# A change to a kernel

A Trainium2 kernel in raw Bass. Each change is traced through the code before it is run; then its result is given, and at the end why.

## The inputs

From the reference program:

~~~python
D_MODEL = 1024
BATCH = 1
SEQ = 256
DEPTH = 1
GRID_W = 64
HEAD_DIM = 64
NA_HEADS = 8
NA_WIN_H = 8
NA_WIN_W = 16
GQA_HEADS = 8
GQA_KV_HEADS = 2
Q_BLOCK = 128
ROPE_THETA = 10000.0
PEER_HEADS = 8
PEER_NKEYS = 128
PEER_EXPERTS = PEER_NKEYS * PEER_NKEYS
PEER_QDIM = 256
PEER_HALF = PEER_QDIM // 2
PEER_TOPK = 16
PEER_CHUNK = 128
EPS = 1e-6
NA_WIDTH = NA_HEADS * HEAD_DIM
GQA_Q_WIDTH = GQA_HEADS * HEAD_DIM
GQA_KV_WIDTH = GQA_KV_HEADS * HEAD_DIM
IN_SPLITS = (NA_WIDTH, NA_WIDTH, NA_WIDTH, GQA_Q_WIDTH, GQA_KV_WIDTH, GQA_KV_WIDTH, D_MODEL, D_MODEL)
IN_WIDTH = sum(IN_SPLITS)
IN_SPLIT_POINTS = tuple(int(p) for p in np.cumsum(IN_SPLITS)[:-1])
GDN_HEADS = 4
GDN_DK = 128
GDN_DV = 128
HG_HEADS = 4
HG_DK = 128
HG_DV = 128
GDN_QK = GDN_HEADS * GDN_DK
GDN_V = GDN_HEADS * GDN_DV
HG_K = HG_HEADS * HG_DK
HG_V = HG_HEADS * HG_DV
D_MIX = GDN_V + HG_V
D_IN = 2 * GDN_QK + 2 * GDN_V + 2 * GDN_HEADS + 2 * HG_K + 2 * HG_V
CONV_K = 4
CHUNK = 64
N_EXPERTS = 64
def setup_inputs(seed=0):
    out = dict(first_inputs(seed))
    for name, value in second_inputs(seed + 1).items():
        if name != "x":
            out[name + "_2"] = value
    return out
def setup_inputs(seed=0):
    import zlib
    import numpy as np
    out = dict(_drawn_inputs(seed))
    spreads = {}
    factors = {'norm1_w_2': 3.744,
     'gdn_norm_w_2': 34.458,
     'hg_lb_2': 8.0,
     'hg_norm_w_2': 28.356,
     'final_norm_w_2': 8.798,
     'norm2_w_2': 8.0,
     'router_bias_2': 7.302}
    for name, (base, spread) in spreads.items():
        noise = np.random.default_rng([zlib.crc32(name.encode()), seed]).standard_normal(out[name].shape)
        drawn = base * np.exp(spread * noise) if base else spread * noise
        out[name] = jnp.asarray(drawn.astype(out[name].dtype))
    for name, factor in factors.items():
        out[name] = (out[name] * factor).astype(out[name].dtype)
    return out
~~~

## The kernel

This version passes the check below. Parts that the changes do not touch are left out, as marked.

~~~python
from contextlib import ExitStack
import numpy as np
import concourse.bass as bass
from concourse import mybir
F32 = mybir.dt.float32
U32 = mybir.dt.uint32
ALU = mybir.AluOpType
ACT = mybir.ActivationFunctionType
AX = mybir.AxisListType.X
P = 128
SLOT = 2048
NS = 8
NEG = -1e30
# ... lines 14 to 20 stand in the diff
        ("rb", 64), ("fin", 1024)]
def offsets(spec):
    at, out = 0, {}
    for name, n in spec:
        out[name] = (at, n)
        at += n
    return out, at
CO, CN = offsets(CONSTS)
VO, VN = offsets(VECS)
RO, RN = offsets(ROWS)
class Lane:
    def __init__(self, sem, strict):
        self.sem, self.strict, self.n, self.items, self.seen = sem, strict, 0, [], {}
    def wait(self, *toks):
        for sem, value in toks:
            if self.seen.get(id(sem), 0) < value:
                self.items.append((sem, value, None))
                self.seen[id(sem)] = value
    def last(self):
        return (self.sem, self.n)
    def do(self, fn, *toks):
        if self.strict and self.n:
            self.wait(self.last())
        self.wait(*toks)
        self.n += 1
        self.items.append((self.sem, 1, fn))
        return (self.sem, self.n)
    def free(self, fn, *toks):
        self.wait(*toks)
        self.n += 1
        self.items.append((self.sem, 1, fn))
        return (self.sem, self.n)
    def quiet(self, fn, *toks):
        self.wait(*toks)
        self.items.append((None, 0, fn))
# ... lines 56 to 64 stand in the diff
            else:
                fn(eng).then_inc(sem, value)
class Banks:
    def __init__(self, ps, which, readers):
        self.ps, self.which, self.readers, self.at = ps, which, readers, 0
    def take(self, lane):
        b = self.which[self.at % len(self.which)]
        self.at += 1
        lane.wait(*self.readers.get(b, []))
        self.readers[b] = []
        return b, self.ps[:, b, :]
class Stream:
    def __init__(self, ring, sems):
        self.ring, self.sems, self.units = ring, sems, []
    def next(self, src):
        n = len(self.units)
        cols = src.shape[-1]
        slot = n % NS
        self.units.append([src, cols, None])
# ... lines 84 to 91 stand in the diff
            lane.dma(self.ring[:, slot * SLOT:slot * SLOT + cols], src, self.sems[slot])
class Arena:
    def __init__(self, t, size):
        self.t, self.size, self.at, self.top = t, size, 0, 0
    def __call__(self, *shape, parts=P):
        n = int(np.prod(shape))
        v = self.t[0:parts, self.at:self.at + n]
        self.at += n
        self.top = max(self.top, self.at)
        assert self.at <= self.size, (self.at, self.size)
        if len(shape) == 2:
            v = v.rearrange("p (a b) -> p a b", b=shape[1])
        elif len(shape) == 3:
            v = v.rearrange("p (a b c) -> p a b c", b=shape[1], c=shape[2])
        elif len(shape) == 4:
            v = v.rearrange("p (a b c d) -> p a b c d", b=shape[1], c=shape[2], d=shape[3])
        return v
def program(nc, I, out, dbg):
    ctx = ExitStack()
    with ctx:
        def sem(name):
            return ctx.enter_context(nc.semaphore(name))
        SIZE = 53200
# ... lines 115 to 120 stand in the diff
        A = Lane(sem("s_scalar"), True)
        G = Lane(sem("s_pool"), True)
# ... lines 123 to 129 stand in the diff
        HT = mem(8, 256)
        MOD = mem(6144)
        CST = mem(CN)
        VEC = mem(VN)
        SM = mem(256)
        base = mem.at
        def const(name):
            a, n = CO[name]
            return CST[:, a:a + n]
        def vec(name):
            a, n = VO[name]
            return VEC[:, a:a + n]
        ident, ones = const("ident"), const("ones")
        eps = const("eps")
        def row_load(name, dst, s, *toks):
            a, n = RO[name]
            A.dma(dst, I["rows"][0:1, a:a + n].to_broadcast([P, n]), s, *toks)
        A.dma(X, I["x"].rearrange("(t p) d -> p t d", p=P), s_x)
        A.dma(CST, I["consts"], s_const)
        A.dma(VEC, I["vecs"], s_vec)
        t_const, t_vec, t_x = (s_const, 16), (s_vec, 16), (s_x, 16)
        readers = {}
        rot = Banks(ps, list(range(8)), readers)
        def mm(o, lhsT, rhs, start, stop, *toks, inc=False):
            def fn(e):
                return e.matmul(o, lhsT, rhs, start=start, stop=stop)
            return T.free(fn, *toks) if inc else T.quiet(fn, *toks)
        def tr(o, in_, *toks, inc=False, n=P):
# ... lines 158 to 175 stand in the diff
            return A.do(lambda e: e.activation(o, a, f, bias=bias, scale=scale, accum_out=accum), *toks)
        def recip(o, a, *toks):
            return V.do(lambda e: e.reciprocal(o, a), *toks)
        def rsum(o, a, *toks):
            return V.do(lambda e: e.tensor_reduce(o, a, AX, ALU.add), *toks)
        def rmax(o, a, *toks):
            return V.do(lambda e: e.tensor_reduce(o, a, AX, ALU.max), *toks)
        def fence():
            toks = [x.last() for x in (T, V, A, G) if x.n]
            for x in (T, V, A, G):
                x.wait(*toks)
        def bc(a, shape):
            return a.to_broadcast(shape)
# ... lines 189 to 192 left out
        def turn(dst, src, evac, *toks):
            last = None
            for t in range(2):
                for q in range(2):
                    b, pb = rot.take(T)
                    for j in range(4):
                        c = 4 * q + j
                        tok = tr(pb[:, j * 128:(j + 1) * 128], src[:, t, c * 128:(c + 1) * 128], *toks, inc=j == 3)
                    last = evac(dst[:, 4 * q:4 * q + 4, t * 128:(t + 1) * 128],
                                pb.rearrange("p (j n) -> p j n", j=4), 4 * q, tok)
                    readers[b] = [last]
            return last
        def dump(name, ap_, *toks):
            if name in dbg:
# ... lines 207 to 209 left out
                for x in (T, V, A, G):
                    x.wait((s_dbg, 16 * dbg["n"]))
        mem.at = base
        SC = SM[:, 0:2]
        XN = mem(2, 1024)
        JK = mem(1024)
        T.wait(t_const)
        V.wait(t_const)
        A.wait(t_const)
# ... lines 219 to 222 left out
        def evac_n1(o, i, c, tok, g=n1):
            return tt(o, i, bc(g[:, c:c + 4].unsqueeze(2), [P, 4, 128]), ALU.mult, tok, t_vec)
        t_h = turn(HT, XN, evac_n1, tok)
        mem.at = base
        for x in (V, A, G, T):
            x.wait(T.last(), V.last(), A.last())
# ... lines 229 to 259 left out
        T.wait(t_h)
# ... lines 261 to 296 left out
        for t in range(2):
# ... lines 298 to 306 left out
            sin = const("sin")[:, t * 64:(t + 1) * 64].rearrange("p (a b c) -> p a b c", a=2, b=2)
            q4 = q.rearrange("p h (a b c) -> p h a b c", a=2, b=2)
            r4 = R1.rearrange("p h (a b c) -> p h a b c", a=2, b=2)
# ... lines 310 to 318 left out
            b2, pb2 = rot.take(T)
            for j in range(4):
                tr(pb[:, j * 128:(j + 1) * 128], R2[:, 2 * j:2 * j + 2, :].rearrange("p h d -> p (h d)"), tok)
            for j in range(2):
                t2 = tr(pb2[:, j * 128:(j + 1) * 128],
# ... lines 324 to 331 left out
        mem.at = mark2
# ... lines 333 to 344 left out
        def scores(i):
            kind, t, h = work[i]
            b, pb = rot6.take(T)
            lo = 64 * (h % 2)
# ... lines 349 to 356 left out
            if kind == 0:
                prev = [info[i - 2]["exp"]] if i >= 2 else []
# ... lines 359 to 362 left out
                src = s
            else:
                rmax(m, pb[:, 0:256], tok)
                src = pb[:, 0:256]
            tk = ts(m, m, -1.0, None, ALU.mult, None)
            prev = [info[i - 3]["tr"]] if i >= 3 else []
# ... lines 369 to 372 left out
        def turns(i):
# ... lines 374 to 377 left out
            prev = [info[i - 3]["pv"]] if i >= 3 else []
# ... lines 379 to 382 left out
        def values(i):
            kind, t, h = work[i]
# ... lines 385 to 392 left out
            if h == 7:
# ... lines 394 to 398 left out
                b, p2 = rot6.take(T)
# ... lines 400 to 403 left out
                V.wait(tok)
# ... lines 405 to 414 left out
        TM = mem(2, 512)
        for j in range(2):
            na, ua, ta = st.next(I["w_pa"][j])
            nb, ub, tb = st.next(I["w_pb"][j])
            for m in range(4):
# ... lines 420 to 426 left out
                t1 = TM[:, c % 2, :]
# ... lines 428 to 432 left out
        for j in range(4):
# ... lines 434 to 437 left out
            T.wait(t_mg)
# ... lines 439 to 441 left out
        mem.at = base
# ... lines 443 to 449 left out
        mem.at = base
        XN = mem(2, 1024)
        JK = mem(1024)
# ... lines 453 to 455 left out
        t_h = turn(HT, XN, lambda o, i, c, tok: evac_n1(o, i, c, tok, g=vec("n2")), tok)
        fence()
        mem.at = base
        SCR = mem(2, 16, 128)
# ... lines 460 to 472 left out
        s_sk = sem("s_sk")
        mem.at = mem_peer
# ... lines 475 to 477 left out
        for j in range(8):
            n, u, tok = st.next(I["w_q"][j])
            def cb(p, t, j=j):
                prev = [tq[j - 2]] if j >= 2 else []
# ... lines 482 to 493 left out
            V.wait(tk)
            for t_ in range(2):
                for p_ in range(2):
                    hp = 2 * j + p_
                    s, s2 = SCR[:, t_, hp, :], S2[:, 0:128]
# ... lines 499 to 501 left out
        iota = const("iota")
# ... lines 503 to 534 left out
        mem.at = mem_peer
# ... lines 536 to 540 left out
        T.wait(*[x for b in range(4) for x in readers.get(b, [])])
        g_pe, b_free, a_free = {}, {}, {}
        def build(half):
            for g in range(32):
                bo, ao = BO[:, g % 2, :, :], AO[:, g % 2, :, :]
                V.wait(*[b_free[k] for k in ((half, g - 2),) if k in b_free])
                if g < 2 and half:
                    V.wait(g_pe["last"])
# ... lines 549 to 564 left out
        acc = [ps[:, b, :] for b in range(4)]
        hid_last = []
        units = {}
# ... lines 568 to 622 left out
        mem.at = base
        SH1, SC1, G1, SH2, SC2, G2 = [MOD[:, i * 1024:(i + 1) * 1024] for i in range(6)]
        s_rw2 = sem("s_rw2")
        XN = mem(2, 1024)
        JK = mem(1024)
# ... lines 628 to 630 left out
        V.wait((s_rw2, 32))
# ... lines 632 to 641 left out
        def evac_plain(o, i, c, tok):
            return copy(o, i, tok)
        t_h = turn(HT, XN, evac_plain, tok)
        fence()
        mem.at = base
        GA = mem(2, 512)
        GB = mem(2, 512)
        IB = mem(2, 512)
        QB = mem(4, 256)
        KB = mem(4, 256)
        LF = mem(4, 256)
        QKV = mem(12, 256)
# ... lines 654 to 663 left out
        tk = tt(LBT[:, 4:8], lb[:, 4:8], LM, ALU.subtract)
        tk = act(LBT, LBT, ACT.Exp, tk)
# ... lines 666 to 671 left out
        for j in range(16):
            n, u, tok = st.next(I["w_in2"][j])
            if j < 6:
# ... lines 675 to 678 left out
                for c in (2 * j, 2 * j + 1):
# ... lines 680 to 684 left out
                    V.wait(A.last())
# ... lines 686 to 690 left out
            elif j < 10:
                def cb(p, t, j=j):
# ... lines 693 to 698 left out
                    A.wait(k)
# ... lines 700 to 711 left out
        b, pb = rot.take(T)
# ... lines 713 to 717 left out
        mem.at = mark3
# ... lines 719 to 724 left out
        tk = act(x1, pb[0:4, 256:512], ACT.Identity, bias=dt)
        readers[b] = [tk]
        act(TMP[0:4, 1, :], x1, ACT.Abs)
        act(TMP[0:4, 1, :], TMP[0:4, 1, :], ACT.Exp, scale=-1.0)
        tk = act(TMP[0:4, 1, :], TMP[0:4, 1, :], ACT.Ln, bias=const("one")[0:4, :])
# ... lines 730 to 745 left out
        tk = V.last()
        for w, (src, dst) in enumerate(((beta, BROW), (gl, GROW))):
# ... lines 748 to 755 left out
        b, pb = rot.take(T)
        for w, src in enumerate((beta, gl)):
# ... lines 758 to 761 left out
        readers[b] = [r]
        SQ = mem(8, 256)
        qk = QKV[:, 0:8, :]
        tk = act(SQ, qk, ACT.Square)
# ... lines 766 to 772 left out
        tk = ts(QKV[:, 0:4, :], QKV[:, 0:4, :], float(128) ** -0.5, None, ALU.mult, None)
        QN, KN = QKV[:, 0:4, :], QKV[:, 4:8, :]
        fence()
        mem.at = mark3 + 256 * 5 + 256 * 8
        KBT = mem(4, 256)
        tk = tt(KBT, KN, BROW, ALU.mult)
        EG = mem(4, 128)
        KPT = mem(4, 128)
        QDT = mem(4, 128)
# ... lines 782 to 784 left out
        VT = mem(2, 512)
        KTOK = mem(512)
        for q in range(3):
            b, pb = rot.take(T)
            for h in range(4):
                src = QKV[:, 8 + h, q * 128:(q + 1) * 128] if q < 2 else KN[:, h, 0:128]
# ... lines 791 to 797 left out
        tk = tt(TL, GROW[:, :, 127:128].rearrange("p a b -> p (a b)"), COL[:, 1, 0, :], ALU.subtract)
        tk = act(TL, TL, ACT.Exp, tk)
# ... lines 800 to 803 left out
        AT = mem(2, 4, 128)
        TT_ = mem(2, 4, 128)
        RT = mem(2, 4, 128)
        XX = mem(2, 4, 128)
        LMK = BROW.rearrange("p h n -> p (h n)").rearrange("p (t h n) -> p t h n", t=2, h=4)
        OA = QKV[:, 8:12, :].rearrange("p c n -> p (c n)").rearrange("p (t n) -> p t n", t=2)
        SS = TMP[:, 0:2, :].rearrange("p a n -> p (a n)")
# ... lines 811 to 826 left out
        for k in range(7):
            for t in range(2):
# ... lines 829 to 831 left out
                for h in range(4):
                    t1 = mm(pb[:, h * 128:(h + 1) * 128], LMK[:, t, h, :], TT_[:, t, h, :], True, True, tk, inc=h == 3)
# ... lines 834 to 836 left out
                b2, pb2 = rot.take(T)
                for h in range(4):
                    mm(pb[:, h * 128:(h + 1) * 128], RT[:, t, h, :], XX[:, t, h, :], True, True, r)
                    t1 = mm(pb2[:, h * 128:(h + 1) * 128], XX[:, t, h, :], RT[:, t, h, :], True, True, inc=h == 3)
# ... lines 841 to 844 left out
        VNEW = XX
        for t in range(2):
            s = slice(t * 128, (t + 1) * 128)
            if t:
                b, pb = rot.take(T)
                for h in range(4):
                    t1 = mm(pb[:, h * 128:(h + 1) * 128], KPT[:, h, :], SS[:, h * 128:(h + 1) * 128], True, True,
# ... lines 852 to 855 left out
            for h in range(4):
                t1 = mm(pb[:, h * 128:(h + 1) * 128], RT[:, t, h, :], VT[:, t, h * 128:(h + 1) * 128], True, True,
# ... lines 858 to 861 left out
            for h in range(4):
                o = pb[:, h * 128:(h + 1) * 128]
                t1 = mm(o, AT[:, t, h, :], VNEW[:, t, h, :], True, t == 0, r, inc=(t == 0 and h == 3))
                if t:
                    t1 = mm(o, QDT[:, h, :], SS[:, h * 128:(h + 1) * 128], False, True, inc=h == 3)
            r2 = copy(OA[:, t, :], pb, t1)
            readers[b] = [r2]
            if t == 0:
                b, pb = rot.take(T)
                for h in range(4):
                    t1 = mm(pb[:, h * 128:(h + 1) * 128], KTOK[:, h * 128:(h + 1) * 128], VNEW[:, 0, h, :], True, True,
# ... lines 873 to 877 left out
        mem.at = mark3 - 12 * 256
# ... lines 879 to 881 left out
        OA = OAK
        OB = mem(2, 512)
        AT = mem(2, 4, 128)
        D = mem(2, 4, 256)
        QE = mem(2, 4, 256)
        KE = mem(2, 4, 256)
        SS = mem(512)
        EB_ = mem(4, 256)
        KTOK = mem(512)
        for t in range(2):
            s = slice(t * 128, (t + 1) * 128)
            b, pb = rot.take(T)
            for h in range(4):
                t1 = mm(pb[:, h * 128:(h + 1) * 128], KB[:, h, s], QB[:, h, s], True, True, inc=h == 3)
# ... lines 896 to 900 left out
        for k in range(7):
            m = 1 << k
            nb = 1024 // (2 * m)
# ... lines 904 to 910 left out
            prev = [pe_lv[k - 2]] if k >= 2 else []
            t1 = tt(QE[:, k % 2, :, :], QB, Dk, ALU.mult, tk, *prev)
            t2 = tt(KE[:, k % 2, :, :], KB, Dk, ALU.mult, tk, *prev, L=G)
            V.wait(t2)
            for t in range(2):
                s = slice(t * 128, (t + 1) * 128)
                b, pb = rot.take(T)
                for h in range(4):
                    tk = mm(pb[:, h * 128:(h + 1) * 128], KE[:, k % 2, h, s], QE[:, k % 2, h, s], True, True,
                            t1, t2, inc=h == 3)
# ... lines 921 to 925 left out
        tk = act(EB_[:, :, 128:256], LF[:, :, 128:256], ACT.Exp, V.last())
        tk = tt(EB_[:, :, 128:256], EB_[:, :, 128:256], QB[:, :, 128:256], ALU.mult, tk)
        tk = tt(EB_[:, :, 0:128], bc(LF[:, :, 127:128], [P, 4, 128]), LF[:, :, 0:128], ALU.subtract)
        tk = act(EB_[:, :, 0:128], EB_[:, :, 0:128], ACT.Exp, tk)
        tk = tt(EB_[:, :, 0:128], EB_[:, :, 0:128], KB[:, :, 0:128], ALU.mult, tk)
        b, pb = rot.take(T)
        for h in range(4):
            t1 = tr(pb[:, h * 128:(h + 1) * 128], EB_[:, h, 0:128], tk, inc=h == 3)
        r = copy(KTOK, pb, t1)
        readers[b] = [r]
        b, pb = rot.take(T)
        for h in range(4):
            t1 = mm(pb[:, h * 128:(h + 1) * 128], KTOK[:, h * 128:(h + 1) * 128], IB[:, 0, h * 128:(h + 1) * 128],
                    True, True, r, inc=h == 3)
        t_ss = copy(SS, pb, t1)
        readers[b] = [t_ss]
        for t in range(2):
            b, pb = rot.take(T)
            for h in range(4):
                o = pb[:, h * 128:(h + 1) * 128]
                t1 = mm(o, AT[:, t, h, :], IB[:, t, h * 128:(h + 1) * 128], True, t == 0, t_ss,
                        inc=(t == 0 and h == 3))
                if t:
                    t1 = mm(o, EB_[:, h, 128:256], SS[:, h * 128:(h + 1) * 128], False, True, inc=h == 3)
            r2 = copy(OB[:, t, :], pb, t1)
# ... lines 951 to 953 left out
        mem.at = mark3 - 12 * 256 + 2048
        ON = mem(2, 1024)
        RWG = mem(640)
        JK = mem(512)
        s_rw3 = sem("s_rw3")
        row_load("gdn", RWG[:, 0:128], s_rw3)
        row_load("hg", RWG[:, 128:640], s_rw3)
        V.wait((s_rw3, 32))
        s4 = SM[:, 172:176]
        for t in range(2):
# ... lines 964 to 976 left out
            stt(ob, ob, s4[:, 0:1], RWG[:, 128:640], ALU.mult, ALU.mult)
            tok = tt(ON[:, t, 512:1024], ob, GB[:, t, :], ALU.mult)
        t_h = turn(HT, ON, evac_plain, tok)
        T.wait(t_h)
        MT = mem(2, 2, 256)
        for j in range(4):
            n, u, tok = st.next(I["w_out2"][j])
            def cb(p, t, j=j):
                c = slice(j * 256, (j + 1) * 256)
                m = MT[:, j % 2, :, :]
                r = tt(m, p, bc(G1[:, c].unsqueeze(1), [P, 2, 256]), ALU.mult, t)
                tt(X[:, :, c], X[:, :, c], m, ALU.add)
                return r
# ... lines 990 to 996 stand in the diff
        s_rw4 = sem("s_rw4")
        row_load("n2b", RWM[:, 0:1024], s_rw4)
        row_load("rb", RWM[:, 1024:1088], s_rw4)
        V.wait((s_rw4, 32))
        ts(JK, SC2, 1.0, None, ALU.add, None)
        tt(RWM[:, 0:1024], RWM[:, 0:1024], JK, ALU.mult)
# ... lines 1003 to 1010 stand in the diff
        SEL = mem(2, 64)
        GS = mem(8, 8)
        GV = mem(8)
        V8 = mem(8)
        I8 = mem(8).bitcast(U32)
        F8 = mem(8)
        OH = mem(8, 64)
        GM = mem(8)
# ... lines 1019 to 1024 stand in the diff
            for k in range(8):
                tk = mm(pb[:, 0:64], HT[:, k, t * 128:(t + 1) * 128], wr[:, k, :], k == 0, k == 7, inc=k == 7)
            sc, se = SCO[:, t, :], SEL[:, t, :]
            tk = act(sc, pb[:, 0:64], ACT.Sigmoid, tk)
            readers[b] = [tk]
            tt(se, sc, RWM[:, 1024:1088], ALU.add, tk)
            for g in range(8):
                V.free(lambda e, g=g, se=se: e.max(out=GS[:, g, :], in_=se[:, 8 * g:8 * g + 8]), V.last())
            tt(GV, GS[:, :, 0:1].rearrange("p a b -> p (a b)"), GS[:, :, 1:2].rearrange("p a b -> p (a b)"), ALU.add)
            V.do(lambda e: e.max(out=V8, in_=GV))
            V.do(lambda e: e.max_index(out=I8, in_max=V8, in_values=GV))
            copy(F8, I8)
            o4 = OH[:, 0:4, 0:8]
            tt(o4, bc(iota[:, 0:8].unsqueeze(1), [P, 4, 8]), bc(F8[:, 0:4].unsqueeze(2), [P, 4, 8]), ALU.is_equal)
            rsum(GM, o4.rearrange("p k e -> p e k"))
            ts(GM, GM, 1.0, -NEG, ALU.subtract, ALU.mult)
            e3 = EM.rearrange("p (g e) -> p g e", g=8)
            tt(e3, se.rearrange("p (g e) -> p g e", g=8), bc(GM.unsqueeze(2), [P, 8, 8]), ALU.add)
            V.do(lambda e: e.max(out=V8, in_=EM))
            V.do(lambda e: e.max_index(out=I8, in_max=V8, in_values=EM))
# ... lines 1045 to 1050 stand in the diff
            tk = ts(GT[:, t, :], EM, z1, 2.5, ALU.mult, ALU.mult)
            b, pb = rot.take(T)
# ... lines 1053 to 1141 stand in the diff
            S.emit(eng)
        @block.scalar
        def _(eng):
            A.emit(eng)
        @block.vector
        def _(eng):
            V.emit(eng)
        @block.tensor
        def _(eng):
            T.emit(eng)
        @block.gpsimd
        def _(eng):
            G.emit(eng)
def top16(V, s, s2, v0, v1, i0, i1):
    n = s.shape[-1]
    s2 = s2[:, 0:n]
# ... lines 1158 to 1162 left out
def constants():
    c = np.zeros((P, CN), np.float32)
    def put(name, v):
        a, n = CO[name]
        c[:v.shape[0], a:a + n] = v.reshape(v.shape[0], n)
# ... lines 1168 to 1175 left out
    put("level", np.stack(lv, 1))
    sel = np.zeros((4, 4, P))
    for h in range(4):
        sel[h, h] = 1
    put("sel", sel)
    inv = np.float32(10000.0) ** (-np.arange(16, dtype=np.float32) / np.float32(16))
    tok = np.arange(256)
    ar = (tok // 64).astype(np.float32)[:, None] * inv[None]
    ac = (tok % 64).astype(np.float32)[:, None] * inv[None]
    cos = np.concatenate([np.cos(ar), np.cos(ar), np.cos(ac), np.cos(ac)], 1)
    sin = np.concatenate([-np.sin(ar), np.sin(ar), -np.sin(ac), np.sin(ac)], 1)
    put("cos", cos.reshape(2, P, 64).transpose(1, 0, 2))
    put("sin", sin.reshape(2, P, 64).transpose(1, 0, 2))
# ... lines 1189 to 1194 stand in the diff
    return np.ascontiguousarray(w.reshape(K // P, P, N // n, n).transpose(2, 1, 0, 3)).reshape(N // n, P, K // P * n)
def chunks(v):
    return v.reshape(-1, P).T
def layout(x):
    d = {"x": x["x"][0], "consts": constants()}
    v = np.zeros((P, VN), np.float32)
    def put(name, a):
        o, n = VO[name]
        v[:a.shape[0], o:o + n] = a.reshape(a.shape[0], n)
    put("n1", chunks(x["norm1_g"][0]))
    put("n2", chunks(x["norm2_g"][0]))
    put("c", chunks(x["c_2"][0]))
    put("conv", x["conv_w_2"][0].reshape(4, 12, P).transpose(2, 1, 0))
# ... lines 1208 to 1224 left out
    d["na_bias"] = np.ascontiguousarray(bias.reshape(2, P, 8, 256).transpose(1, 0, 2, 3))
    d["w_in"] = columns(x["w_in"][0], 256)
    d["w_pa"] = columns(x["w_proj_a"][0], 512)
    d["w_pb"] = columns(x["w_proj_b"][0], 512)
    d["w_out"] = columns(x["w_out"][0], 256)
    d["w_q"] = columns(x["peer_w_q"][0], 256)
    d["subkeys"] = np.ascontiguousarray(x["peer_sub_keys"][0].transpose(3, 0, 1, 2)).reshape(P, 2048)
    u = x["peer_u"][0].reshape(P, P, 8, P).transpose(0, 3, 2, 1).reshape(P, P, 1024)
    d["peer"] = np.concatenate([u, x["peer_v"][0].reshape(P, P, 1024)], 2)
    d["b_ada"] = x["b_ada_2"]
    d["w_ada"] = np.ascontiguousarray(x["w_ada_2"][0].reshape(8, P, 3, 2048).transpose(0, 2, 1, 3))
# ... lines 1236 to 1246 stand in the diff
    import numpy as _np
    import concourse.bacc as _bacc
    from concourse import mybir as _mybir
    from concourse.bass_utils import run_bass_kernel_spmd as _run
    nc = _bacc.Bacc("TRN2", target_bir_lowering=False, num_devices=1)
    arrays, I = {}, {}
    for name, a in layout({k: _np.asarray(v) for k, v in inputs.items()}).items():
        a = _np.ascontiguousarray(a)
        arrays[f"in_{name}"] = a
        I[name] = nc.dram_tensor(f"in_{name}", a.shape, _mybir.dt.from_np(a.dtype), kind="ExternalInput").ap()
    out = nc.dram_tensor("out_0", (256, 1024), _mybir.dt.float32, kind="ExternalOutput").ap()
    program(nc, I, out, {})
    r = _run(nc, [arrays], core_ids=[0])
    return r.results[0]["out_0"].reshape(1, 256, 1024)
~~~

## The check

Each version is built for the chip and then run in the instruction-level simulator with its race detector on. The run must end, and the outputs must be finite and agree with the reference within bounds. A version can fail by a data race, a semaphore race, a deadlock, NaN or inf, wrong values, a read of memory that it has not written, or a refusal by the build. The simulator fills memory that was never written with NaN and refuses most reads of bytes that still belong to an earlier tile. The race detector takes semaphore waits and drains, with what follows from them, as order. Queue order serves between TensorE's matmuls and transposes, except in the row-tile case below; on another engine it does not order a compute instruction's write after an earlier compute instruction's read, whatever the distance. It also counts as data races, when nothing orders them, two engines on one PSUM bank and 32-partition quadrant, reads included; two matmuls from different row tiles of one tiling mode into one bank and quadrant; and two Pool instructions in which different Q7 cores both read or both write the same 16 partitions, the cores being counted from each operand's start partition. A wait on an engine's compute instruction covers its earlier compute instructions. Most reads of SBUF or PSUM bytes last written under another tensor's name are refused, padding included.

## Change 1, to the kernel above

~~~diff
--- before.py
+++ after.py
@@ -14,7 +14,7 @@
 LOW = -3e38
 EPS = 1e-6
 CONSTS = [("ident", 128), ("ones", 128), ("triu", 128), ("level", 7 * 128), ("sel", 4 * 128), ("cos", 128),
-          ("sin", 128), ("iota", 128), ("eps", 1), ("one", 1)]
+          ("sin", 128), ("iota", 128), ("eps", 1), ("one", 1), ("strict", 128), ("tok", 2)]
 VECS = [("n1", 8), ("n2", 8), ("c", 8), ("conv", 48), ("lb", 8), ("w8", 64), ("router", 512), ("alog", 1),
         ("dt", 1)]
 ROWS = [("qn", 64), ("kn", 64), ("nf", 1024), ("n1b", 1024), ("gdn", 128), ("hg", 512), ("n2b", 1024),
@@ -56,9 +56,21 @@
     def dma(self, out, in_, sem, *toks):
         self.wait(*toks)
         self.items.append((sem, 16, lambda e: e.dma_start(out, in_)))
-    def emit(self, eng):
-        for sem, value, fn in self.items:
-            if fn is None:
+    def fork(self, sem):
+        side = Lane(sem, self.strict)
+        side.seen = dict(self.seen)
+        return side
+    def choose(self, flag, zero, other):
+        self.items.append(("branch", flag, (zero.items, other.items)))
+    def emit(self, eng, items=None):
+        for sem, value, fn in self.items if items is None else items:
+            if sem == "branch":
+                word = eng.value_load(value, min_val=0, max_val=1)
+                with eng.If(word == 0):
+                    self.emit(eng, fn[0])
+                with eng.Else():
+                    self.emit(eng, fn[1])
+            elif fn is None:
                 eng.wait_ge(sem, value)
             elif sem is None:
                 fn(eng)
@@ -84,8 +96,9 @@
         return n, self.ring[:, slot * SLOT:slot * SLOT + cols], (self.sems[slot], 16 * (n // NS + 1))
     def done(self, n, *toks):
         self.units[n][2] = toks
-    def queue(self, lane):
-        for n, (src, cols, _) in enumerate(self.units):
+    def queue(self, lane, lo, hi):
+        for n in range(lo, hi):
+            src, cols, _ = self.units[n]
             slot = n % NS
             if n >= NS:
                 lane.wait(*self.units[n - NS][2])
@@ -115,6 +128,8 @@
         big = ctx.enter_context(nc.sbuf_tensor("big", [P, SIZE], F32))
         ps = ctx.enter_context(nc.psum_tensor("ps", [P, 8, 512], F32))
         gscratch = nc.dram_tensor("gscratch", [64, 256], F32, kind="Internal").ap()
+        hs = nc.dram_tensor("hscratch", [256, 1024], F32, kind="Internal").ap()
+        ys = nc.dram_tensor("yscratch", [2048, 1024], F32, kind="Internal").ap()
         mem = Arena(big, SIZE)
         T = Lane(sem("s_tensor"), False)
         V = Lane(sem("s_vector"), True)
@@ -123,7 +138,7 @@
         S = Lane(sem("s_sync"), False)
         s_const, s_x, s_vec, s_bias, s_rows = sem("s_const"), sem("s_x"), sem("s_vec"), sem("s_bias"), sem("s_rows")
         s_b, s_gst, s_out, s_dbg = sem("s_b"), sem("s_gst"), sem("s_out"), sem("s_dbg")
-        s_gb = [sem(f"s_gb{i}") for i in range(2)]
+        s_hst = sem("s_hst")
         ring = mem(NS * SLOT)
         st = Stream(ring, [sem(f"s_ring{i}") for i in range(NS)])
         X = mem(2, 1024)
@@ -158,18 +173,18 @@
             def fn(e):
                 return e.transpose(o, in_, ident[0:n, 0:n])
             return T.free(fn, *toks) if inc else T.quiet(fn, *toks)
-        def tt(o, a, b, op, *toks, L=V):
-            return L.do(lambda e: e.tensor_tensor(o, a, b, op), *toks)
-        def ts(o, a, s1, s2, op0, op1, *toks, L=V):
+        def tt(o, a, b, op, *toks, L=None):
+            return (L or V).do(lambda e: e.tensor_tensor(o, a, b, op), *toks)
+        def ts(o, a, s1, s2, op0, op1, *toks):
             if op1 is None:
-                return L.do(lambda e: e.tensor_scalar(o, a, s1, None, op0), *toks)
-            return L.do(lambda e: e.tensor_scalar(o, a, s1, s2, op0, op1), *toks)
+                return V.do(lambda e: e.tensor_scalar(o, a, s1, None, op0), *toks)
+            return V.do(lambda e: e.tensor_scalar(o, a, s1, s2, op0, op1), *toks)
         def stt(o, a, s, b, op0, op1, *toks):
             return V.do(lambda e: e.scalar_tensor_tensor(out=o, in0=a, scalar=s, in1=b, op0=op0, op1=op1), *toks)
-        def copy(o, a, *toks, L=V):
+        def copy(o, a, *toks, L=None):
             if L is A:
                 return A.do(lambda e: e.activation(o, a, ACT.Copy), *toks)
-            return L.do(lambda e: e.tensor_copy(o, a), *toks)
+            return (L or V).do(lambda e: e.tensor_copy(o, a), *toks)
         def act(o, a, f, *toks, bias=0.0, scale=1.0, accum=None):
             if accum is None:
                 return A.do(lambda e: e.activation(o, a, f, bias=bias, scale=scale), *toks)
@@ -990,7 +1005,176 @@
             st.done(n, toks_(u, tok, 8, HT, cb))
         dump("xc", X, V.last())
         fence()
+        def by_slots():
+            XG = mem(4, 1024)
+            XT = mem(2, 8, 128)
+            SL = mem(2, 256)
+            HD = mem(2, 256)
+            HX = mem(2, 2, 128)
+            YB = mem(3, 1024)
+            gate = LIST
+            rots = Banks(ps, list(range(8)), readers)
+            s_g = [sem(f"s_gather{i}") for i in range(4)]
+            s_s = [sem(f"s_scatter{i}") for i in range(3)]
+            t0 = V.do(lambda e: e.memset(XG, 0.0))
+            got, xt, hx, t_tr, t_up, t_hd, t_ht, t_dn = {}, {}, {}, {}, {}, {}, {}, {}
+            def gather(e_):
+                G.wait(t0, *([t_tr[e_ - 4]] if e_ >= 4 else []))
+                G.items.append((s_g[e_ % 4], 16, lambda e: e.indirect_dma_start(
+                    XG[:, e_ % 4, :], None, hs, bass.IndirectOffsetOnAxis(ap=GI[:, e_:e_ + 1], axis=0),
+                    bounds_check=255, oob_is_err=False)))
+            def turn_in(e_):
+                b1, p1 = rots.take(T)
+                b2, p2 = rots.take(T)
+                for k in range(8):
+                    o = (p1 if k < 4 else p2)[:, (k % 4) * 128:(k % 4 + 1) * 128]
+                    t1 = tr(o, XG[:, e_ % 4, k * 128:(k + 1) * 128], (s_g[e_ % 4], 16 * (e_ // 4 + 1)), inc=k % 4 == 3)
+                    if k == 3:
+                        th = t1
+                t_tr[e_] = t1
+                prev = [t_up[e_ - 2]] if e_ >= 2 else []
+                ra = copy(XT[:, e_ % 2, 0:4, :], p1.rearrange("p (k n) -> p k n", k=4), th, *prev, L=A)
+                rv = copy(XT[:, e_ % 2, 4:8, :], p2.rearrange("p (k n) -> p k n", k=4), t1, *prev)
+                readers[b1], readers[b2] = [ra], [rv]
+                xt[e_] = (ra, rv)
+            def up(e_):
+                b, pb = rots.take(T)
+                for q in range(2):
+                    n, u, tok = st.next(I["wgu"][e_, q])
+                    w = u.rearrange("p (k n) -> p k n", k=4)
+                    for k in range(4):
+                        t1 = mm(pb, XT[:, e_ % 2, 4 * q + k, :], w[:, k, :], q == 0 and k == 0, q == 1 and k == 3, tok,
+                                *xt[e_], inc=k == 3)
+                    st.done(n, t1)
+                t_up[e_] = t1
+                prev = [t_hd[e_ - 2]] if e_ >= 2 else []
+                r = act(SL[:, e_ % 2, :], pb[:, 0:256], ACT.Silu, t1, *prev)
+                prev = [t_ht[e_ - 2]] if e_ >= 2 else []
+                r = stt(HD[:, e_ % 2, :], SL[:, e_ % 2, :], gate[:, e_, 2:3], pb[:, 256:512], ALU.mult, ALU.mult, r,
+                        *prev)
+                readers[b] = [r]
+                t_hd[e_] = r
+            def turn_hidden(e_):
+                b, pb = rots.take(T)
+                for k in range(2):
+                    t1 = tr(pb[:, k * 128:(k + 1) * 128], HD[:, e_ % 2, k * 128:(k + 1) * 128], t_hd[e_], inc=k == 1)
+                t_ht[e_] = t1
+                prev = [t_dn[e_ - 2]] if e_ >= 2 else []
+                r = copy(HX[:, e_ % 2, :, :], pb[:, 0:256].rearrange("p (k n) -> p k n", k=2), t1, *prev, L=A)
+                readers[b] = [r]
+                hx[e_] = r
+            def down(e_):
+                n, u, tok = st.next(I["wd"][e_])
+                w = u.rearrange("p (k n) -> p k n", k=2)
+                outs_ = []
+                for c in range(2):
+                    b, pb = rots.take(T)
+                    for k in range(2):
+                        t1 = mm(pb, HX[:, e_ % 2, k, :], w[:, k, c * 512:(c + 1) * 512], k == 0, k == 1, tok, hx[e_],
+                                inc=k == 1)
+                    prev = [(s_s[e_ % 3], 16 * (e_ // 3))] if e_ >= 3 else []
+                    r = copy(YB[:, e_ % 3, c * 512:(c + 1) * 512], pb, t1, *prev, L=V if c else A)
+                    readers[b] = [r]
+                    outs_.append(r)
+                t_dn[e_] = t1
+                st.done(n, t1)
+                G.wait(*outs_)
+                G.items.append((s_s[e_ % 3], 16, lambda e: e.indirect_dma_start(
+                    ys, bass.IndirectOffsetOnAxis(ap=SI[:, e_:e_ + 1], axis=0), YB[:, e_ % 3, :], None,
+                    bounds_check=2047, oob_is_err=False)))
+            for e_ in range(3):
+                gather(e_)
+            turn_in(0)
+            for i in range(65):
+                if i < 64:
+                    up(i)
+                if i >= 1:
+                    turn_hidden(i - 1)
+                if i + 1 < 64:
+                    if i + 3 < 64:
+                        gather(i + 3)
+                    turn_in(i + 1)
+                if i >= 1:
+                    down(i - 1)
+            mem.at = mem_ways
+            YL = mem(4, 2, 1024)
+            s_y = [sem(f"s_y{i}") for i in range(4)]
+            for x in (A, V):
+                x.wait(*[(s_s[i], 16 * len(range(i, 64, 3))) for i in range(3)], T.last(), A.last(), V.last())
+            yv = ys.rearrange("(t p k) d -> k p t d", p=P, k=8)
+            yt = {}
+            for k in range(8):
+                A.dma(YL[:, k % 4, :, :], yv[k], s_y[k % 4], *([yt[k - 4]] if k >= 4 else []))
+                tok = (s_y[k % 4], 16 * (k // 4 + 1))
+                yt[k] = copy(ROUT, YL[:, 0, :, :], tok) if k == 0 else tt(ROUT, ROUT, YL[:, k % 4, :, :], ALU.add, tok)
+        def densely():
+            GX = mem(2, 4, 256)
+            SL = mem(2, 2, 256)
+            HD = mem(2, 2, 256)
+            EG_ = 4
+            rotm = Banks(ps, [4, 5, 6, 7], readers)
+            s_gb = [sem(f"s_gb{i}") for i in range(2)]
+            last_use = {}
+            t_hd = {}
+            t_dn = {}
+            def up(e_):
+                (na, ua, ta), (nb, ub, tb) = st.next(I["wgu"][e_, 0]), st.next(I["wgu"][e_, 1])
+                if e_ % EG_ == 0:
+                    q = e_ // EG_
+                    src = gscratch[e_:e_ + EG_, :].unsqueeze(0).to_broadcast([P, EG_, 256])
+                    G.dma(GX[:, q % 2, :, :], src, s_gb[q % 2], *([last_use[q - 2]] if q >= 2 else []))
+                wa, wb = [u.rearrange("p (k n) -> p k n", k=4) for u in (ua, ub)]
+                pbs = []
+                for g in range(2):
+                    b, pb = rotm.take(T)
+                    for m in range(2):
+                        for k in range(8):
+                            w = wa if k < 4 else wb
+                            t1 = mm(pb[:, m * 256:(m + 1) * 256], w[:, k % 4, (2 * g + m) * 128:(2 * g + m + 1) * 128],
+                                    HT[:, k, :], k == 0, k == 7, ta, tb, inc=(m == 1 and k == 7))
+                    pbs.append((b, pb, t1))
+                st.done(na, t1)
+                st.done(nb, t1)
+                (bg, pg, t1), (bu, pu, t2) = pbs
+                sl, hd = SL[:, e_ % 2, :, :], HD[:, e_ % 2, :, :]
+                prev = [t_hd[e_ - 2]] if e_ >= 2 else []
+                r = act(sl, pg.rearrange("p (m n) -> p m n", m=2), ACT.Silu, t1, *prev)
+                readers[bg] = [r]
+                prev = [t_dn[e_ - 2]] if e_ >= 2 else []
+                r = tt(hd, sl, pu.rearrange("p (m n) -> p m n", m=2), ALU.mult, r, t2, *prev)
+                readers[bu] = [r]
+                q = e_ // EG_
+                r = tt(hd, hd, bc(GX[:, q % 2, e_ % EG_, :].unsqueeze(1), [P, 2, 256]), ALU.mult,
+                       (s_gb[q % 2], 16 * (q // 2 + 1)))
+                last_use[q] = r
+                t_hd[e_] = r
+            def down(e_):
+                nd, ud, td = st.next(I["wd"][e_])
+                w = ud.rearrange("p (k n) -> p k n", k=2)
+                hd = HD[:, e_ % 2, :, :]
+                for t in range(2):
+                    for c in range(2):
+                        for k in range(2):
+                            t1 = mm(acc[2 * t + c], hd[:, k, t * 128:(t + 1) * 128], w[:, k, c * 512:(c + 1) * 512],
+                                    e_ == 0 and k == 0, e_ == 63 and k == 1, td, t_hd[e_],
+                                    inc=(t == 1 and c == 1 and k == 1))
+                st.done(nd, t1)
+                t_dn[e_] = t1
+            for e_ in range(65):
+                if e_ < 64:
+                    up(e_)
+                if e_ >= 1:
+                    down(e_ - 1)
+            for t in range(2):
+                for c in range(2):
+                    copy(ROUT[:, t, c * 512:(c + 1) * 512], acc[2 * t + c], T.last())
         mem.at = base
+        LIST = mem(64, 4)
+        GI = mem(64).bitcast(U32)
+        SI = mem(64).bitcast(U32)
+        FLAG = mem(1)
+        FLI = mem(1).bitcast(mybir.dt.int32)
+        mem_branch = mem.at
         XN = mem(2, 1024)
         RWM = mem(1024 + 64)
         JK = mem(1024)
@@ -1003,8 +1187,8 @@
         for t in range(2):
             rstd(SC[:, t:t + 1], X[:, t, :], 1024, JK, V.last())
             stt(XN[:, t, :], X[:, t, :], SC[:, t:t + 1], RWM[:, 0:1024], ALU.mult, ALU.mult)
-            tok = tt(XN[:, t, :], XN[:, t, :], SH2, ALU.add)
-        t_h = turn(HT, XN, evac_plain, tok)
+            tok_xn = tt(XN[:, t, :], XN[:, t, :], SH2, ALU.add)
+        t_h = turn(HT, XN, evac_plain, tok_xn)
         T.wait(t_h)
         wr = vec("router").rearrange("p (k n) -> p k n", k=8)
         SCO = mem(2, 64)
@@ -1019,6 +1203,12 @@
         EM = mem(64)
         GT = mem(2, 64)
         GTT = mem(256)
+        MS, RK, PM = mem(2, 64), mem(2, 64), mem(2, 64)
+        RH = mem(2, 64, 4)
+        PH = mem(8, 128)
+        INV = mem(64)
+        SHS = mem(2, 256)
+        SHH = mem(2, 256)
         z1 = SM[:, 176:177]
         for t in range(2):
             b, pb = rot.take(T)
@@ -1045,6 +1235,7 @@
             copy(F8, I8)
             tt(OH, bc(iota[:, 0:64].unsqueeze(1), [P, 8, 64]), bc(F8.unsqueeze(2), [P, 8, 64]), ALU.is_equal)
             rsum(EM, OH.rearrange("p k e -> p e k"))
+            copy(MS[:, t, :], EM)
             tt(EM, EM, sc, ALU.mult)
             rsum(z1, EM)
             recip(z1, z1)
@@ -1053,89 +1244,124 @@
             tk = tr(pb[0:64, 0:128], GT[:, t, :], tk, inc=True)
             t_gt = copy(GTT[0:64, t * 128:(t + 1) * 128], pb[0:64, 0:128], tk)
             readers[b] = [t_gt]
-        G.dma(gscratch, GTT[0:64, :], s_gst, t_gt)
         dump("gt", GT, t_gt)
+        A.dma(gscratch, GTT[0:64, :], s_gst, t_gt)
+        A.dma(hs.rearrange("(t p) d -> p t d", p=P), XN, s_hst, tok_xn)
+        TOK, strict = const("tok"), const("strict")
+        for t in range(2):
+            V.do(lambda e, t=t: e.tensor_tensor_scan(RK[:, t, :], ones[:, 0:64], MS[:, t, :], 0.0, ALU.mult, ALU.add))
+            tt(RK[:, t, :], RK[:, t, :], MS[:, t, :], ALU.subtract)
+            tok8 = SM[:, 177:178]
+            ts(tok8, TOK[:, t:t + 1], 8.0, None, ALU.mult, None)
+            r4 = RH[:, t, :, :]
+            tt(r4[:, :, 0:1], bc(TOK[:, t:t + 1].unsqueeze(1), [P, 64, 1]), bc(ones[:, 0:1].unsqueeze(1), [P, 64, 1]),
+               ALU.mult)
+            ts(r4[:, :, 1:2], RK[:, t, :].unsqueeze(2), tok8, None, ALU.add, None)
+            copy(r4[:, :, 2:3], GT[:, t, :].unsqueeze(2))
+            tk = copy(r4[:, :, 3:4], bc(ones[:, 0:1].unsqueeze(1), [P, 64, 1]))
+        b, pb = rot.take(T)
+        mm(pb[:, 0:64], strict, MS[:, 0, :], True, True, tk)
+        mm(pb[:, 64:128], ones, MS[:, 0, :], True, False)
+        mm(pb[:, 64:128], strict, MS[:, 1, :], False, True)
+        mm(pb[:, 128:192], ones, MS[:, 0, :], True, False)
+        t1 = mm(pb[:, 128:192], ones, MS[:, 1, :], False, True, inc=True)
+        rmax(FLAG, pb[:, 128:192], t1)
+        ts(FLAG, FLAG, 128.5, None, ALU.is_gt, None)
+        t_flag = copy(FLI, FLAG)
+        ts(PM, pb[:, 0:128].rearrange("p (t e) -> p t e", t=2), 1.0, None, ALU.add, None)
+        tk = V.last()
+        readers[b] = [tk]
+        tt(PM, PM, MS, ALU.mult)
+        ts(PM, PM, -1.0, None, ALU.add, None)
+        bl, pl = rot.take(T)
+        ph = []
+        for e_ in range(64):
+            for t in range(2):
+                n = 2 * e_ + t
+                d = PH[:, n % 8, :]
+                prev = [ph[n - 8]] if n >= 8 else []
+                tk = V.free(lambda e, d=d, t=t, e_=e_: e.tensor_scalar(d, iota, PM[:, t, e_:e_ + 1], None,
+                                                                       ALU.is_equal), V.last(), *prev)
+                t1 = mm(pl[:, 4 * e_:4 * e_ + 4], d, RH[:, t, e_, :], t == 0, t == 1, tk, inc=True)
+                ph.append(t1)
+        r = copy(LIST, pl[:, 0:256].rearrange("p (e w) -> p e w", w=4), t1)
+        readers[bl] = [r]
+        ts(INV.unsqueeze(2), LIST[:, :, 3:4], -4096.0, 4096.0, ALU.mult, ALU.add)
+        tt(GI.unsqueeze(2), LIST[:, :, 0:1], INV.unsqueeze(2), ALU.add)
+        t_list = tt(SI.unsqueeze(2), LIST[:, :, 1:2], INV.unsqueeze(2), ALU.add)
+        wgu = [st.next(I["wsgu"][i]) for i in range(2)]
+        nd, ud, td = st.next(I["wsd"])
+        pbs = []
+        for m in range(4):
+            if m % 2 == 0:
+                b, pb = rot.take(T)
+                pbs.append((b, pb))
+            for k in range(8):
+                w = wgu[k // 4][1].rearrange("p (k n) -> p k n", k=4)
+                t1 = mm(pb[:, (m % 2) * 256:(m % 2 + 1) * 256], w[:, k % 4, m * 128:(m + 1) * 128], HT[:, k, :],
+                        k == 0, k == 7, wgu[k // 4][2], inc=(m % 2 == 1 and k == 7))
+        st.done(wgu[0][0], t1)
+        st.done(wgu[1][0], t1)
+        r = act(SHS, pbs[0][1].rearrange("p (m n) -> p m n", m=2), ACT.Silu, t1)
+        readers[pbs[0][0]] = [r]
+        r = tt(SHH, SHS, pbs[1][1].rearrange("p (m n) -> p m n", m=2), ALU.mult, r)
+        readers[pbs[1][0]] = [r]
+        w = ud.rearrange("p (k n) -> p k n", k=2)
+        for t in range(2):
+            for c in range(2):
+                b, pb = rot.take(T)
+                for k in range(2):
+                    t1 = mm(pb, SHH[:, k, t * 128:(t + 1) * 128], w[:, k, c * 512:(c + 1) * 512], k == 0, k == 1,
+                            td, r, inc=k == 1)
+                s_ = slice(c * 512, (c + 1) * 512)
+                r2 = tt(JK[:, s_], pb, G2[:, s_], ALU.mult, t1)
+                readers[b] = [r2]
+                tt(X[:, t, s_], X[:, t, s_], JK[:, s_], ALU.add)
+        st.done(nd, t1)
+        A.wait((s_hst, 16), (s_gst, 16))
         fence()
-        mem.at = base
-        GX = mem(2, 4, 256)
-        SL = mem(2, 2, 256)
-        HD = mem(2, 2, 256)
-        EG_ = 4
-        G.wait((s_gst, 16))
-        rotm = Banks(ps, [4, 5, 6, 7], readers)
-        T.wait(*[x for b in range(4) for x in readers.get(b, [])])
-        last_use = {}
-        t_hd = {}
-        t_dn = {}
-        downs = {}
-        def up(e_):
-            wg, wu, wd = (I["wg"][e_], I["wu"][e_], I["wd"][e_]) if e_ < 64 else (I["wsg"], I["wsu"], I["wsd"])
-            ng, ug, tg = st.next(wg)
-            nu, uu, tu = st.next(wu)
-            nd, ud, td = st.next(wd)
-            downs[e_] = (nd, ud, td)
-            if e_ < 64 and e_ % EG_ == 0:
-                q = e_ // EG_
-                src = gscratch[e_:e_ + EG_, :].unsqueeze(0).to_broadcast([P, EG_, 256])
-                G.dma(GX[:, q % 2, :, :], src, s_gb[q % 2], *([last_use[q - 2]] if q >= 2 else []))
-            pbs = []
-            for n, u, tk in ((ng, ug, tg), (nu, uu, tu)):
-                w = u.rearrange("p (k n) -> p k n", k=8)
-                b, pb = rotm.take(T)
-                for m in range(2):
-                    for k in range(8):
-                        t1 = mm(pb[:, m * 256:(m + 1) * 256], w[:, k, m * 128:(m + 1) * 128], HT[:, k, :],
-                                k == 0, k == 7, tk, inc=(m == 1 and k == 7))
-                st.done(n, t1)
-                pbs.append((b, pb, t1))
-            (bg, pg, t1), (bu, pu, t2) = pbs
-            sl, hd = SL[:, e_ % 2, :, :], HD[:, e_ % 2, :, :]
-            prev = [t_hd[e_ - 2]] if e_ >= 2 else []
-            r = act(sl, pg.rearrange("p (m n) -> p m n", m=2), ACT.Silu, t1, *prev)
-            readers[bg] = [r]
-            prev = [t_dn[e_ - 2]] if e_ >= 2 else []
-            r = tt(hd, sl, pu.rearrange("p (m n) -> p m n", m=2), ALU.mult, r, t2, *prev)
-            readers[bu] = [r]
-            if e_ < 64:
-                q = e_ // EG_
-                r = tt(hd, hd, bc(GX[:, q % 2, e_ % EG_, :].unsqueeze(1), [P, 2, 256]), ALU.mult,
-                       (s_gb[q % 2], 16 * (q // 2 + 1)))
-                last_use[q] = r
-            t_hd[e_] = r
-        def down(e_):
-            nd, ud, td = downs[e_]
-            w = ud.rearrange("p (k n) -> p k n", k=2)
-            hd = HD[:, e_ % 2, :, :]
-            for t in range(2):
-                for c in range(2):
-                    for k in range(2):
-                        t1 = mm(acc[2 * t + c], hd[:, k, t * 128:(t + 1) * 128], w[:, k, c * 512:(c + 1) * 512],
-                                e_ == 0 and k == 0, e_ == 64 and k == 1, td, t_hd[e_],
-                                inc=(t == 1 and c == 1 and k == 1))
-            st.done(nd, t1)
-            t_dn[e_] = t1
-        for e_ in range(66):
-            if e_ < 65:
-                up(e_)
-            if e_ >= 1:
-                down(e_ - 1)
-        fence()
-        mem.at = base
+        for x in (T, V, G):
+            x.wait((s_hst, 16), (s_gst, 16), V.last(), T.last(), A.last())
+        n0 = len(st.units)
+        mem.at = mem_branch
+        ROUT = mem(2, 1024)
+        mem_ways = mem.at
+        main, before = (T, V, A, G, S), list(st.units)
+        sides = {}
+        for way in ("slots", "dense"):
+            T, V, A, G, S = [x.fork(sem(f"s_{way}_{n}")) for x, n in zip(main, "TVAGS")]
+            st.units = list(before)
+            readers.clear()
+            mem.at = mem_ways
+            if way == "slots":
+                by_slots()
+            else:
+                densely()
+            toks = [x.last() for x in (T, V, A) if x.n]
+            for x in (T, V, A, G, S):
+                x.wait(*toks)
+            st.queue(S, n0 + NS, len(st.units))
+            S.wait(*toks)
+            sides[way] = (T, V, A, G, S)
+        T, V, A, G, S = main
+        st.queue(S, 0, n0 + NS)
+        for x, a_, b_ in zip(main, sides["slots"], sides["dense"]):
+            x.wait(t_flag)
+            x.choose(FLI[0:1, 0:1], a_, b_)
+        readers.clear()
+        mem.at = mem_ways
         XM = mem(2, 1024)
         RWF = mem(1024)
         JK = mem(1024)
         s_rw5 = sem("s_rw5")
         row_load("fin", RWF, s_rw5)
         for t in range(2):
-            for c in range(2):
-                s = slice(c * 512, (c + 1) * 512)
-                tt(XM[:, t, s], acc[2 * t + c], G2[:, s], ALU.mult, T.last())
+            tt(XM[:, t, :], ROUT[:, t, :], G2, ALU.mult)
             tk = tt(X[:, t, :], X[:, t, :], XM[:, t, :], ALU.add)
             rstd(SC[:, t:t + 1], X[:, t, :], 1024, JK, tk)
             tk = stt(XM[:, t, :], X[:, t, :], SC[:, t:t + 1], RWF, ALU.mult, ALU.mult, (s_rw5, 16))
         A.dma(out.rearrange("(t p) d -> p t d", p=P), XM, s_out, tk)
         A.wait((s_out, 16))
-        st.queue(S)
         block = ctx.enter_context(nc.Block())
         @block.sync
         def _(eng):
@@ -1189,6 +1415,8 @@
     put("iota", np.tile(np.arange(P, dtype=np.float32), (P, 1)))
     put("eps", np.full((P, 1), EPS))
     put("one", np.ones((P, 1)))
+    put("strict", (t > s).astype(np.float32))
+    put("tok", np.arange(256, dtype=np.float32).reshape(2, P).T)
     return c
 def columns(w, n):
     K, N = w.shape
@@ -1236,11 +1464,11 @@
     w = x["w_in_2"][0]
     d["w_in2"] = columns(np.concatenate([w[:, :2048], w[:, 2056:]], 1), 256)
     d["w_out2"] = columns(x["w_out_2"][0], 256)
-    for n, k in (("wg", "w_gate_2"), ("wu", "w_up_2")):
-        d[n] = np.ascontiguousarray(x[k][0].reshape(64, 8, P, 256).transpose(0, 2, 1, 3)).reshape(64, P, 2048)
+    gu = np.concatenate([x["w_gate_2"][0], x["w_up_2"][0]], 2)
+    d["wgu"] = np.ascontiguousarray(gu.reshape(64, 2, 4, P, 512).transpose(0, 1, 3, 2, 4)).reshape(64, 2, P, 2048)
+    gu = np.concatenate([x["ws_gate_2"][0], x["ws_up_2"][0]], 1)
+    d["wsgu"] = np.ascontiguousarray(gu.reshape(2, 4, P, 512).transpose(0, 2, 1, 3)).reshape(2, P, 2048)
     d["wd"] = np.ascontiguousarray(x["w_down_2"][0].reshape(64, 2, P, 1024).transpose(0, 2, 1, 3)).reshape(64, P, 2048)
-    d["wsg"] = columns(x["ws_gate_2"][0], 256)[0]
-    d["wsu"] = columns(x["ws_up_2"][0], 256)[0]
     d["wsd"] = columns(x["ws_down_2"][0], 1024)[0]
     return d
 def kernel(**inputs):
~~~

### Trace

1. Hunks in order.
   - Constants gain "strict" (128) and "tok" (2).
   - `Lane` gains `fork` and `choose`, and `emit` gains a branch on a loaded word.
   - `Stream.queue` takes a range.
   - Two DRAM scratches are added, `hs` and `ys`; `s_hst` appears and `s_gb` moves.
   - `tt`, `ts` and `copy` resolve `V` late.
   - `by_slots` and `densely` are added. LIST, GI, SI, FLAG and FLI sit at `base`.
   - The routing part builds masks, ranks, lists and the flag.
   - The shared expert moves ahead of the branch. Both ways are traced and `choose` emits them.
   - The final part reads `ROUT`. The host layout packs `wgu` and `wsgu`.

2. Constants. Columns come to 128·3+896+512+128·3+2 = 2178, then +130 = 2308. The put of "strict" is `(t > s)`. The matmul computes lhsT.T @ MS, so out[m] = sum over k of strict[k,m]·MS[k], which needs k < m. The definitions of `s` and `t` are left out; "triu" probably uses the same pair. With `s` as rows and `t` as columns this is an exclusive prefix. Nothing printed contradicts it.

3. Ranks. `PM[:,0]` is the number of earlier partitions in tile 0 choosing e. `PM[:,1]` is all of tile 0 plus the strict prefix of tile 1. Then +1, times MS, −1 gives −1 for unchosen tokens and the position otherwise. `iota == PM` gives a one-hot row, and `pl[:,4e:4e+4]` receives (token, 8·token+rank, gate, 1).
   - Is fp32 matmul exact enough? The simulator's fp32 path serves the rest of the kernel.
   - `RK` is an inclusive scan: state = ones·state + MS. Subtracting MS gives 0..7 for the chosen experts.

4. PSUM bits in that bank. `mm(pb[:,0:64], start, stop)`, then [64:128] start=True, then False, then [128:192] start=True, then False. Each start clears the bank's bits. Group 2 finishes before group 3 starts, so no open sum is lost. In `pl`, the pair for e_ is start then accumulate, in sequence. Closed.

5. PH reuse. Slot n % 8 waits on `ph[n-8]`, the matmul of step n−8. `V.free` waits on V.last(), so PM is ordered. T waits on tk. All right.

6. Dtypes. `tt(GI.unsqueeze(2), LIST..., INV)` writes fp32 into a uint32 view: the ALU is fp32 and converts on output. An unused slot gives 0+4096 → 4096 > 255, so it is skipped. SI is 4096 > 2047, also skipped. `ts(... -4096, 4096, mult, add)` gives 0 where the word is 1. Values are exact integers.
   - Shapes: GI.unsqueeze(2) is [P,64,1] and LIST[:,:,0:1] is [P,64,1]. `ts(r4[:,:,1:2], RK.unsqueeze(2), tok8)` matches.
   - `bc(TOK[:,t:t+1].unsqueeze(1),[P,64,1])`: [P,1,1] to [P,64,1], legal.

7. PSUM readers of `pb`: `rmax(FLAG, pb[:,128:192], t1)` is on V, then ts on PM, and readers[b] = tk. T takes bank `bl`, another one, while V reads. Closed.

8. Before the branch: A.dma of `hs` from XN waits tok_xn. XN lies at mem_branch. Does anything overwrite XN? ROUT, at the same place, is written inside the sides. A waits (s_hst,16), and every lane waits it too. S is the exception: it only waits for t_flag and only writes the ring. Closed.
   - `JK` in the shared expert: `tt(JK, pb, G2)` on V is strict. JK's earlier reader was V. Is G2 in MOD still live? It is also read at the end, as before.

9. Value load: `x.choose(FLI[0:1,0:1])` on each of five engines, after `x.wait(t_flag)`. FLI is written by V copy, fp32 → int32. V itself waits on its own t_flag because strict or last() covers it. The flag is 0 when max count ≤ 128. Each engine reads the same word, so all go the same way. FLI lies before `mem_branch` and is not overwritten. In `emit`, `sem == "branch"` compares a semaphore object with a string, which is False for the rest.

10. Tokens after the branch. Main V's counter was n at the fork. The side lanes use separate semaphores `s_slots_V` and so on, starting at n=0. `seen` is copied from main. `toks` at the end of the side use side semaphores, and every side lane waits on them inside its branch. Main continues with `A`, `V` counters unchanged: V.do in the tail waits V.last() = the old value, already met. V's last side instruction is waited within the side. Then `tt(XM, ROUT, G2)` follows those waits. Closed.
   - Do `first side V.do` calls with n=0 miss a wait on main's last? `fork` has n=0, so no strict wait; but main V waited V.last() explicitly in `for x in (T,V,G)`. A did `A.wait(hst, gst)` and then `fence()`, which waits all four lasts. Closed.

11. `fence()` comes after the wait on `(s_hst,16)`. G has gather data in `hs` with `(s_hst,16)` waited. The `fence` closure uses T, V, A, G by name; rebinding in `program` makes them late-bound, and inner functions see the current value. `L=None` addresses the default-argument trap. `rot.take(T)` gets it explicitly. `turn_in` passes `L=A`, and copy tests `L is A`: both are side A.

12. Semaphores. Count: 2·5 sides, 5 main, 8 ring, s_gather 4, s_scatter 3, s_y 4, s_gb 2, and 15 named. 51, below the 256 on the core, of which some are reserved.

13. Ring. S main queues units 0..n0+8−1, using `self.units`, which at that moment is the dense list. Do the first NS units after n0 agree between ways? Slots order: up(0) takes wgu[0,0], wgu[0,1] (units 0,1). At i=0 nothing else; i=1 up(1): units 2,3, then down(0): wd0 (4); up(2): 5,6; down(1): 7. Dense: up(0): 0,1; i=1: up(1) 2,3; down(0): 4; up(2): 5,6; down(1): 7. The same first eight.
   - Their slot waits use `units[n-NS][2]`, units before n0, whose done tokens are main. `list(before)` is shallow, but those units are finished. For n ≥ n0+8 inside a side, waits use side tokens of that side. `st.queue(S, n0+NS, ...)` uses side S with `seen` copied from main S before any main queueing; that is harmless.
   - Main S's queue waits are appended before the branch; units n0..n0+7 load before t_flag. S has no deadlock: t_flag needs only earlier units, and the shared weights are earlier.
   - Do ring semaphores agree? Both ways have 64·3 = 192 units, so final counts match.

14. Race detector on ring loads in slots: T's `st.done(n, t1)` in up(e) for unit q: t1 with inc at k==3. Good. A semaphore race on a ring sem: the increments of unit n and n+8 are separated by T's use. T waited for value n, then S waits on T. Good.

15. Slots gather. G.wait(t0) and t_tr[e−4]. XG slot e%4, semaphore s_g[e%4]; T waits 16·(e//4+1). e=0..2 gathered first, then at i: gather(i+3), turn_in(i+1). For i=1, gather(4) waits t_tr[0], which is traced. i=60: gather(63). Good. Rows skipped by bounds retain earlier XG values, zeros first, so finite. Gate on an unused slot is 0.
   - G appends directly to items after waits. Does G's indirect DMA read GI, written by V (t_list)? Fence covers it. `hs` is complete.
   - XG's overwriting of slot e%4: previous gather of e−4 landed, since T waited before t_tr. T's wait implies order.

16. Does the gather of e_ ≥ 4 read late-bound `e_`? The lambda is inside gather(e_), a parameter, so it is bound. G in gather is the enclosing variable used at trace time. The lambda does not use G. `SI`, `GI`, `XG` are not rebound. `YB` is local. But `ys`, `hs`: `hs` is not reassigned in the printed lines.

17. YB writes: `prev = (s_s[e%3], 16·(e//3))` for e ≥ 3, so the scatter of e−3 has completed: it is number (e−3)//3+1 = e//3. Both A and V wait. Scatters hit distinct rows of `ys`: rows 8·token+rank, each pair once. Unused ones are skipped. Two scatters in flight with disjoint rows. Would the race detector treat an indirect DMA conservatively as a write of the whole `ys`? Three semaphores let scatters e, e+1, e+2 be unordered. That depends on the detector resolving offsets, and the Trainium skill does not say.

18. HX: copy on A waits t_dn[e−2]. HD: V waits t_ht[e−2]; SL: A waits t_hd[e−2]. XT: A and V wait t_up[e−2]. t_up[e−2] at turn_in(e): up(e−2) traced at i=e−2 and turn_in(e) at i=e−1. Good. Banks: readers over eight banks; each take waits the previous readers. In `turn_in` b1 is read by A while b2 is read by V, separate banks. In `up` A reads pb[0:256], then V reads pb[256:512] after r; readers = V's. V's stt waits A. Fine.

19. Rotation start. `readers.clear()` drops main readers, but the fence covers them: V and A are waited by T. `rot` inside the sides is unused; dense uses rotm on banks 4..7 and acc 0..3. In dense, `start` at e=0, k=0 for acc banks, one group per bank. Dense last `stop` at 63. Copies after T.last().

20. YL at `mem_ways` overlays XG and XT. A and V wait all scatters (22, 21, 21), T.last, A.last, V.last. YL spans 8192 floats, over XG (4096), XT (2048), SL, HD, HX, part of YB (from 7680). YB's readers, the scatters, are waited. G gathers: all consumed by T. Reads of `ys`: all 2048 rows are written when every token has 8 ranks. `yv[k]` is rows (t,p,k), i.e. token·8+k. ROUT: V copy then adds. YL reload k ≥ 4 waits yt[k−4]. The old `ys` was written through an indirect DMA, complete.

21. Space. Ring 16384, X 2048, HT 2048, MOD 6144, CST 2308, VEC 738, SM 256: base near 30000, plus the omitted terms. LIST and the rest: 256+64+64+2 = 386. Slots: ROUT 2048, XG 4096, XT 2048, SL 512, HD 512, HX 512, YB 3072, well under 53200. The routing block: XN 2048, RWM 1088, JK 1024, small ones about 1770, RH 512, PH 1024, SHS/SHH 1024: fine. The peer phase, with the largest omitted sum, grows by 130 floats; `SIZE` is 53200 and is untouched. SBUF is 212800 of about 212992 bytes. The peer total cannot be formed.

22. Uninitialised reads: `copy(MS)` from EM before the multiply is right. MS for t=1 exists. `FLI` is all 128 partitions. ROUT's writer is V either way. Name-based refusal: `big` is one tensor, so no other name.

23. DMA queues. `A.dma(gscratch, GTT)` waits t_gt of the last tile; V.last strict covers t=0. In the dense way `G.dma(GX)` reads gscratch after s_gst. `s_gst` 16 once. `last_use[q-2]` is traced before. Good. G's side `toks` come from T, V, A only; G.dma consumption is covered by V.

24. Weighing. The two ways share counts, the first eight units coincide, and every reuse has a wait. The riskiest new accesses are the indirect DMAs over `hs` and `ys` and the five-engine branch on FLI; `x.wait(t_flag)`, the closing `x.wait(*toks)` and the per-slot semaphores close them. Residual doubts are the detector's treatment of unordered scatters, and the builder's treatment of `value_load` and of the branch. The forecast is a pass.

Verdict before the run: it passes the check (chance of passing: 70 in 100).

### Result

The version deadlocked.

~~~text
DeadlockException: Deadlock detected!
simulate(): machine quiescent with 6 timeline(s) still parked — deadlock:
  Core 0: PE waits for SP, SP waits for PE.
  The program has branches, so an instruction said to be still to come may never run.
  Core 0: PE is stuck at I-13176 (EventSemaphore, just before kernel.py:170): s_ring0 (Sem115) is 432 and must be >= 448. SP I-488 (DMACopy, kernel.py:58) would add 16, but comes 1 instruction after I-487, where SP is stuck; 45 more instructions would add to it.
  Core 0: SP is stuck at I-487 (EventSemaphore, just before kernel.py:58): s_slots_T (Sem127) is 20 and must be >= 448. PE I-13180 (Matmult, kernel.py:170) would add 1, but comes 4 instructions after I-13176, where PE is stuck; 427 more instructions would add to it.
  Core 0: ACT is stuck at I-2231 (EventSemaphore, just before kernel.py:190): s_slots_T (Sem127) is 20 and must be >= 22. PE I-13180 (Matmult, kernel.py:170) would add 1, but comes 4 instructions after I-13176, where PE is stuck; 427 more instructions would add to it.
  Core 0: PL is stuck at I-17946 (EventSemaphore, just before kernel.py:1082): s_slots_A (Sem129) is 11 and must be >= 15. ACT I-2232 (Activation, kernel.py:190) would add 1, but comes 1 instruction after I-2231, where ACT is stuck; 244 more instructions would add to it.
  Core 0: DVE is stuck at I-7316 (TensorScalarPtr, kernel.py:183): s_slots_A (Sem129) is 11 and must be >= 12. ACT I-2232 (Activation, kernel.py:190) would add 1, but comes 1 instruction after I-2231, where ACT is stuck; 244 more instructions would add to it.
~~~

## Trying a fix

PE waits for `s_ring0` at 448, the first load that a side queues, unit n0 + 8. SP, before that load, waits for `s_slots_T` at 448. An expert gives T seven counted instructions (two in `turn_in`, two in `up`, one in `turn_hidden`, two in `down`), so 448 is the last of 64; PE stands at 20, before `up(3)`. The new loop `for x in (T, V, A, G, S): x.wait(*toks)` puts the side's final tokens on S before `st.queue(S, n0 + NS, len(st.units))`. ACT, DVE and PL only follow PE. It also raises `seen`, so the queue's own T waits are elided. The repair leaves S out of that loop; `S.wait(*toks)` after the queue already closes the side. The shared loop mends the dense way too.

~~~diff
--- before.py
+++ after.py
@@ -1339,5 +1339,5 @@
                 densely()
             toks = [x.last() for x in (T, V, A) if x.n]
-            for x in (T, V, A, G, S):
+            for x in (T, V, A, G):
                 x.wait(*toks)
             st.queue(S, n0 + NS, len(st.units))
~~~

SP now issues unit n0 + 8 once T has finished unit n0, whose token lies in `up(0)`, already passed; later loads follow one ring turn behind, and each slot's reuse keeps its T wait. SP still ends behind T, V and A. No memory or semaphore is added. The remaining risk is what the stop at `up(3)` hid: overlapping scatters into `ys`, the reads of `ys`, and the join after the branch. Their waits recount well, so a pass is likely. Chance of passing: 80 in 100.

The patched version passed the check.

The run confirms that the slots way, the one taken in the failing run, now ends with correct outputs; the patched version was not run on a chip. The patch cures the fault: the removed wait guarded nothing, and `S.wait(*toks)` still follows the loads, so no part of the change is given up. The dense way is mended by the same line, but nothing printed shows it running. The forecast counts overlapping scatters among what the stop hid, yet scatters 0 and 1 had been issued.

## Why change 1 failed

The deciding rule is from the code: `emit` plays a lane's items in list order, so a wait appended before a load holds that load. The Trainium skill's DMA page says that a DMA's semaphore wait happens on the issuing sequencer before dispatch, so a chip would hang too. Before the change, one `st.queue(S)` listed every unit, and S carried only the waits for slot reuse.

The trace in hindsight. Step 10 read the faulty line and passed it: "`toks` at the end of the side use side semaphores, and every side lane waits on them inside its branch." It assumed that every lane's work was already in its list. T, V, A and G have theirs, but side S is empty until the next statement, `st.queue(S, n0 + NS, len(st.units))`.

Step 13 said "S has no deadlock", having argued it only for the main queue of `n0..n0+7`. For the side queue it looked at `seen` and slot tokens, not at what already stood in front of the loads. Step 8 said of S that "it only waits for t_flag and only writes the ring", but side S also waits for `toks`, and does so before its loads. Step 21 gives `VEC` 738 columns where the printed `VECS` sum to 658, a slip without effect on the result. Step 13 had listed the eight preloaded units correctly. Continuing to `up(3)`, which takes the ninth, and asking who loads it would have met the misplaced wait.

Step 24 then counted "the closing `x.wait(*toks)`" among the protections. The indirect DMAs and the branch that it called riskiest needed no edit for the patched version to pass.

To carry over. Where a change adds a wait to a lane or splits the lane's queue, write out that lane's items in order and check that no wait precedes an item which the awaited instruction itself needs; here a wait on the branch's end preceded loads that the branch consumes. Trace the first unit past the preload, here the ninth.
